# A change to a kernel

A Trainium2 kernel in Tile. Each change is traced through the code before it is run; then its result is given, and at the end why.

## The inputs

From the reference program:

~~~python
D_MODEL = 1024
BATCH = 1
SEQ = 512
DEPTH = 2
HEAD_DIM = 64
D_FF = 2816
ROPE_THETA = 10000.0
NORM_EPS = 1e-6
NEG_INF = -1e30
A_HEADS = 4
A_VDIM = 2 * HEAD_DIM
A_OUT = A_HEADS * A_VDIM
A_QBLOCK = 128
A_SIZES = (2 * A_HEADS * HEAD_DIM, 2 * A_HEADS * HEAD_DIM, A_OUT)
A_COLS = sum(A_SIZES)
B_HEADS = 8
B_DIM = B_HEADS * HEAD_DIM
B_W_RANK = 64
B_A_RANK = 64
B_G_RANK = 128
B_GN_EPS = 64e-5
B_SIZES = (B_DIM, B_DIM, B_DIM, B_W_RANK, B_A_RANK, B_G_RANK)
B_COLS = sum(B_SIZES)
AB_COLS = A_COLS + B_COLS
C_HEADS = 8
C_KV_GROUPS = 2
C_HPG = C_HEADS // C_KV_GROUPS
C_OUT = C_HEADS * HEAD_DIM
C_KVW = C_KV_GROUPS * HEAD_DIM
CMP_BLOCK = 32
CMP_STRIDE = 16
CMP_HIDDEN = 256
SLC_BLOCK = 64
N_SELECT = 16
WINDOW = 512
C_QBLOCK = 64
FORCE_BONUS = 1e4
C_SIZES = (C_OUT, C_KVW, C_KVW, C_KVW, C_KVW, C_KVW, C_KVW, 3 * C_HEADS)
C_COLS = sum(C_SIZES)
D_HEADS = 4
D_QK = 64
D_V = 128
D_OUT = D_HEADS * D_V
D_CHUNK = 64
D_CONV = 4
D_COLS = sum(D_SIZES)
~~~

The reference program's inputs, by name, type and shape:

~~~text
x: float32 [1, 512, 1024]
ffa_norm: float32 [2, 1024]
ffa_gate: float32 [2, 1024, 2816]
ffa_up: float32 [2, 1024, 2816]
ffa_down: float32 [2, 2816, 1024]
mix_norm: float32 [2, 1024]
ffb_norm: float32 [2, 1024]
ffb_gate: float32 [2, 1024, 2816]
ffb_up: float32 [2, 1024, 2816]
ffb_down: float32 [2, 2816, 1024]
ab_w_in: float32 [1, 1024, 3328]
ab_w_out: float32 [1, 1024, 1024]
diff_lam: float32 [1, 4, 64]
diff_subln: float32 [1, 128]
rwkv_mu: float32 [1, 1792]
rwkv_w0: float32 [1, 512]
rwkv_w2: float32 [1, 64, 512]
rwkv_a0: float32 [1, 512]
rwkv_a2: float32 [1, 64, 512]
rwkv_g2: float32 [1, 128, 512]
rwkv_kk: float32 [1, 512]
rwkv_ka: float32 [1, 512]
rwkv_rk: float32 [1, 8, 64]
rwkv_lnw: float32 [1, 512]
rwkv_lnb: float32 [1, 512]
cd_w_in: float32 [1, 1024, 2848]
cd_w_out: float32 [1, 1024, 1024]
nsa_pe_k: float32 [1, 32, 64]
nsa_w1_k: float32 [1, 2048, 256]
nsa_w2_k: float32 [1, 256, 64]
nsa_pe_v: float32 [1, 32, 64]
nsa_w1_v: float32 [1, 2048, 256]
nsa_w2_v: float32 [1, 256, 64]
mlstm_conv_w: float32 [1, 4, 512]
mlstm_conv_b: float32 [1, 512]
mlstm_ig_b: float32 [1, 4]
mlstm_fg_b: float32 [1, 4]
mlstm_norm: float32 [1, 512]
final_norm: float32 [1024]
~~~

## The kernel

This version passes the check below. Parts that the changes do not touch are left out, as marked.

~~~python
import math
from contextlib import ExitStack, contextmanager, nullcontext
import numpy as np
import concourse.bass as bass
import concourse.tile as tile
from concourse import mybir
F32 = mybir.dt.float32
FR = mybir.dt.float32r
BF = mybir.dt.bfloat16
AF = mybir.ActivationFunctionType
ALU = mybir.AluOpType
AX = mybir.AxisListType
P = 128
T = 512
NT = T // P
D = 1024
KD = D // P
DFF = 2816
NF = DFF // P
HF = NF // 2
EPS = 1e-6
NEG = -1e30
LC = 64
NCH = T // LC
EH = math.exp(-0.5)
N_CMP = 31
LEVELS = (2, 4, 8, 16)
def _rope(pos):
    inv = (10000.0 ** (-np.arange(0, 64, 2, dtype=np.float32) / 64)).astype(np.float32)
    ang = np.asarray(pos, np.float32)[:, None] * inv[None, :]
    ang = np.concatenate([ang, ang], axis=-1).astype(np.float32)
    sgn = np.concatenate([-np.ones(32, np.float32), np.ones(32, np.float32)])
    cos, sin = np.cos(ang).T, np.sin(ang).T
    return np.tile(cos, (2, 1)), np.tile(sin, (2, 1)), np.tile(sin * sgn[:, None], (2, 1))
def _pack(parts):
    cols, at = [], {}
    n = 0
    for name, a in parts:
        a = np.asarray(a, np.float32).reshape(P, -1)
        at[name] = (n, a.shape[1])
        n += a.shape[1]
        cols.append(a)
    return np.ascontiguousarray(np.concatenate(cols, axis=1)), at
def _constants():
# ... lines 45 to 55 left out
    rwkv = [
# ... lines 57 to 61 left out
        ("reset", np.tile((np.arange(T) % LC != 0), (P, 1))),
    ]
    end = 16 * np.arange(N_CMP) + 31
    ccos, csin, _ = _rope(end)
# ... lines 66 to 75 left out
CONST = _constants()
HALF = (slice(0, 64), slice(64, 128))
LAM0 = 0.8 - 0.6 * math.exp(-0.3 * 0)
H64 = lambda ap: ap.rearrange("p (c t) -> p c t", t=LC)
BUFS = {
    "": {"raw": 3, "wsp": 3, "tmp": 3},
    "ffn": {"xi": NT, "xn": 2, "g": 2, "u": 2, "hhi": HF, "hlo": HF},
    "m0": {"rkv": 4, "wag": 2, "tr": 4, "pc": 2, "AR": 2, "Sr0": 2, "Sr1": 2, "X": 3, "Y": 2, "w1": 2, "S": 7, "Sq": 2,
           "bonus": 1, "dq": 1, "dk": 1, "sm_m": 4, "sm_e": 2, "smT": 1, "z": 4, "ss": 2, "junk": 1},
    "m1": {"mqk": 4, "og": 4, "pair": 2, "mz": 3, "pe": 2, "pe_raw": 2, "nqs": 2, "nk": 2, "nkl": 2, "nv": 2, "ce": 2, "cst": 2, "nz": 3, "ethi": 2,
           "etlo": 2, "sm_m": 2, "sm_e": 5, "mvt": 1, "junk": 2},
}
BANKS = {"mm": 2, "s": 2, "t": 2, "ov": 1, "ms": 1}
TURNS = ("mm", "s", "t", "ov", "mm", "s", "t", "ms")
STREAMS0 = {"mm": "mm", "pi": "s", "s": "t", "pc": "ov", "py": "ms", "aux": "ms"}
STREAMS1 = {"aux": "ms", **{n: n for n in BANKS}}
AHEAD = {"inv": 200, "chain": 700}
# ... lines 93 to 100 left out
OUT_LAST = ORDER1[-1][0]
SCALE_DVE = ((1, 1), (3, 1))
class Trunk:
    def __init__(self, ctx, tc, a):
        self.tc, self.nc, self.a = tc, tc.nc, a
        nc = self.nc
        pool = lambda name, bufs, **kw: ctx.enter_context(tc.tile_pool(name=name, bufs=bufs, **kw))
# ... lines 108 to 113 left out
        self.ps = pool("ps", 1, space=bass.MemoryType.PSUM)
        self.x, self.vecs = [None] * KD, {}
        self.xw = [None] * KD
        self.rstd = None
        self.table, self.looked_up = None, []
        self.norm_next = True
        arr, at = CONST["main"]
        main = self.cp.tile([P, arr.shape[1]], F32, name="c_main")
        self.main = lambda name: main[:, at[name][0]:at[name][0] + P]
        self.ident, self.ones, self.causal_t = self.main("ident"), self.main("ones"), self.main("causal_t")
        self.load_main = lambda c0, c1: nc.sync.dma_start(main[:, c0:c1], a["c_main"][:, c0:c1])
        self.eps = self.cp.tile([P, 1], F32, name="eps")
        nc.vector.memset(self.eps, EPS)
        self.identb = self.cp.tile([P, P], BF, name="identb")
        self.causal = self.cp.tile([P, 2 * P], BF, name="causal")
    @contextmanager
    def phase(self, name, streams):
        with self.tc.tile_pool(name=name, bufs=1, reuse_waits="tile") as pool:
            self.pool, self.streams, self.turn, self.bufs = pool, streams, 0, BUFS[name]
            yield pool
    def psum(self, stream="mm"):
        if isinstance(self.streams, dict):
            tag = self.streams[stream]
        elif stream == "aux":
            tag = TURNS[-1]
        else:
            tag = self.streams[self.turn % len(self.streams)]
            self.turn += 1
        return self.ps.tile([P, T], F32, name="ps", tag="ps_" + tag, bufs=BANKS[tag])
    def temp(self):
        return self.tmp.tile([P, T], F32, name="t", tag="t")
    def tile(self, name, shape=(P, T), dt=F32):
        return self.pool.tile(list(shape), dt, name=name, bufs=self.bufs.get(name, 1))
    def behind(self, ins, before):
        for b in before:
            self.tc.add_manual_dep(ins.ins, b.ins.name, mybir.DependencyInfo(
                mybir.DependencyClass.NoSync, mybir.DependencyReason.DATA), reason="table")
        return ins
    def act(self, *args, **kw):
        ins = self.nc.scalar.activation(*args, **kw)
        if self.table is not None:
            self.behind(ins, [self.table])
        self.looked_up.append(ins)
    def use_table(self, name):
        load = self.nc.scalar.preload_act_table_set(name)
        self.table = self.behind(load, self.looked_up)
        self.looked_up = []
    def log_exp_table(self):
        self.use_table("natural_log_exp_and_others")
    def load_const(self, pool, name):
        arr, at = CONST[name]
        t = pool.tile([P, arr.shape[1]], F32, name=f"c_{name}")
        self.nc.sync.dma_start(t, self.a[f"c_{name}"])
        return {k: t[:, o:o + n] for k, (o, n) in at.items()}, at
    def load_vectors(self, rows, dma):
        nc = self.nc
        total = sum(n for _, _, n in rows)
        vr = self.tile("vr", (total, P))
# ... lines 172 to 177 left out
        vecs = self.cp.tile([P, total], F32, name="vecs_" + rows[0][0])
        nc.vector.tensor_copy(vecs, p[:, :total])
        n0 = 0
        for name, _, n in rows:
            self.vecs[name] = vecs[:, n0:n0 + n]
            n0 += n
    def late_vectors(self):
# ... lines 185 to 201 left out
        ], self.nc.gpsimd.dma_start)
    def vec(self, name, i):
        return self.vecs[name][:, i:i + 1]
    def mm3(self, out, w, x, start, stop):
        mm = self.nc.tensor.matmul
        mm(out, w[0], x[0], start=start, stop=False)
        mm(out, w[0], x[1], start=False, stop=False)
        mm(out, w[1], x[0], start=False, stop=stop)
    def weights(self, srcs, shape):
        nc = self.nc
        n = shape[0] * shape[1]
        view = lambda t: t[:, :n].rearrange("p (k c) -> p k c", k=shape[0])
        raw = self.raw.tile([P, D], F32, name="wraw")
        if sum(src[1].shape[-1] * src[1].shape[0] for src in srcs) < shape[1] * P:
            nc.gpsimd.memset(raw, 0.0)
        for c, src, *r0 in srcs:
            r0 = r0[0] if r0 else 0
            nc.sync.dma_start(view(raw)[r0:r0 + src.shape[0], :, c:c + src.shape[-1]], src)
        hi = self.wsp.tile([P, D], FR, name="whi")
        lo = self.wsp.tile([P, D], FR, name="wlo")
        nc.scalar.activation(hi[:, :n], raw[:, :n], AF.Copy)
        nc.vector.tensor_sub(lo[:, :n], raw[:, :n], hi[:, :n].bitcast(F32))
        return view(hi), view(lo)
    def column_weights(self, w, *cols):
        if len(cols) == 1 and isinstance(cols[0], int):
            cols = ((0, cols[0], P),)
        return self.weights([(o, w[:, c:c + n].rearrange("(k p) c -> p k c", p=P)) for o, c, n in cols], (KD, P))
    def split_x(self, src, k, scale=None):
        nc = self.nc
        hi = self.xwp.tile([P, T], FR, name="xhi", tag="xhi")
        lo = self.xwp.tile([P, T], FR, name="xlo", tag="xlo")
        if scale is None:
            nc.scalar.activation(hi, src, AF.Copy)
            nc.vector.tensor_sub(lo, src, hi.bitcast(F32))
        else:
            nc.scalar.activation(hi, src, AF.Copy, scale=scale)
            nc.vector.scalar_tensor_tensor(lo, src, scale, hi.bitcast(F32), op0=ALU.mult, op1=ALU.subtract)
        return hi, lo
    def set_x(self, k, xt, norm=None):
        nc = self.nc
        self.x[k], self.norm_next = xt, norm is not None
        if norm is not None:
            self.xw[k] = self.split_x(xt, k, norm(k))
        self.add_square(k)
        if k == KD - 1 and norm is not None:
            self.set_rstd()
    def add_square(self, k):
        nc = self.nc
        sq = self.temp()
        nc.scalar.activation(sq, self.x[k], AF.Square)
        if k == 0:
            self.acc = sq
        else:
            (nc.gpsimd if self.norm_next else nc.vector).tensor_add(self.acc, self.acc, sq)
    def set_rstd(self):
        nc = self.nc
        p = self.psum("aux")
        with self.tc.high_priority(-20):
            nc.tensor.matmul(p, self.ones, self.acc, start=True, stop=True)
        s = self.temp()
        self.act(s, p, AF.Sqrt, bias=self.eps, scale=1.0 / D)
        self.rstd = self.cp.tile([P, T], F32, name="rstd")
        nc.vector.reciprocal(self.rstd, s)
    def load_x(self, norm, first=()):
        nc, a = self.nc, self.a
        self.load_main(0, P)
        xs = [self.tile("xi", (P, D)) for t in range(NT)]
        nc.sync.dma_start(xs[0], a["x"][0, :P, :])
        self.load_vectors([("ffa", a["ffa_norm"].rearrange("l (r p) -> (l r) p", p=P), 16)], nc.sync.dma_start)
        for t in range(1, NT):
            nc.sync.dma_start(xs[t], a["x"][0, t * P:(t + 1) * P, :])
        ps = [self.psum("mm" if k < KD - 1 else "aux") for k in range(KD)]
        for k, p in enumerate(ps):
            for t in range(NT):
                nc.tensor.transpose(p[:, t * P:(t + 1) * P], xs[t][:, k * P:(k + 1) * P], self.ident)
        def keep(k):
            self.x[k] = self.xp.tile([P, T], F32, name="x")
            nc.scalar.activation(self.x[k], ps[k], AF.Copy)
        self.ready = []
        for k, p in enumerate(ps):
            self.xw[k] = self.split_x(p, k, norm(k))
            if k < len(first):
                self.ready.append(self.column_weights(first[k], 0))
                keep(k)
        for k in range(len(first), KD):
            keep(k)
    def after_load(self):
        nc = self.nc
        self.load_main(P, 4 * P)
        for k in range(KD):
            self.add_square(k)
        self.set_rstd()
        nc.vector.tensor_copy(self.identb, self.ident)
        nc.vector.memset(self.causal[:, :P], 0.0)
        nc.vector.tensor_copy(self.causal[:, P:], self.main("causal"))
        self.late_vectors()
    def ffn(self, wg, wu, wd, norm, load=None, out=None):
        nc = self.nc
        with self.phase("ffn", TURNS if load is None else TURNS[:-1]):
            if load is not None:
                self.load_x(load, (wg, wu))
            for half in range(2):
                hs = []
                for i in range(HF):
                    ft = half * HF + i
                    ws = [self.ready.pop(0) if self.ready else self.column_weights(w, ft * P) for w in (wg, wu)]
                    pg, pu = self.psum(), self.psum()
                    cut = KD - 1 if ft == 0 else KD
                    for k0, k1 in ((0, cut), (cut, KD)):
                        for p, w in zip((pg, pu), ws):
                            for k in range(k0, k1):
                                self.mm3(p, (w[0][:, k], w[1][:, k]), self.xw[k], k == 0, k == KD - 1)
                    if self.rstd is None:
                        self.after_load()
                    g = self.tile("g")
                    nc.vector.tensor_mul(g, pg, self.rstd)
                    self.act(g, g, AF.Silu)
                    u = self.tile("u")
                    nc.vector.tensor_mul(u, pu, self.rstd)
                    nc.vector.tensor_mul(u, u, g)
                    hi, lo = self.tile("hhi", dt=FR), self.tile("hlo", dt=FR)
                    nc.scalar.activation(hi, u, AF.Copy)
                    nc.vector.tensor_sub(lo, u, hi.bitcast(F32))
                    hs.append((hi, lo))
                for dp in range(0, KD, 2):
                    pd = [self.psum(), self.psum()]
                    for i0 in range(0, HF, 4):
                        n = min(4, HF - i0)
                        r0 = (half * HF + i0) * P
                        w = self.weights([(0, wd[r0:r0 + n * P, dp * P:dp * P + 256].rearrange(
                            "(k p) c -> p k c", p=P))], (n, 256))
                        for j, p in enumerate(pd):
                            for i in range(n):
                                self.mm3(p, (w[0][:, i, j * P:j * P + P], w[1][:, i, j * P:j * P + P]), hs[i0 + i],
                                         i0 + i == 0, i0 + i == HF - 1)
                    for j, p in enumerate(pd):
                        x = self.x[dp + j]
                        nc.vector.scalar_tensor_tensor(x, p, 0.5, x, op0=ALU.mult, op1=ALU.add)
                        if half:
                            self.set_x(dp + j, x, norm)
                            if out is not None:
                                self.finish_part(dp + j)
            if out is not None:
                self.finish(out)
    def project(self, *cols):
        w = self.column_weights(self.w_in, *cols)
        p = self.psum("mm")
        for k in range(KD):
            self.mm3(p, (w[0][:, k], w[1][:, k]), self.xw[k], k == 0, k == KD - 1)
        return p
    def scaled(self, name, *cols, scale=None):
        p = self.project(*cols)
        t = self.tile(name) if name else self.temp()
        if scale is None:
            self.nc.vector.tensor_mul(t, p, self.rstd)
        else:
            self.nc.vector.scalar_tensor_tensor(t, p, scale, self.rstd, op0=ALU.mult, op1=ALU.mult)
        return t
    def out_project(self, w, rows, outs, last, norm, ring=None):
        nc = self.nc
        os_, ws = [], []
        if ring:
            ohi, olo = [self.tile(ring, (P, 2, T), FR).rearrange("p a t -> p (a t)") for _ in range(2)]
        else:
            ohi = self.wsp.tile([P, D], FR, name="whi")
            olo = self.wsp.tile([P, D], FR, name="wlo")
# ... lines 368 to 375 left out
        for d in range(KD):
# ... lines 377 to 381 left out
            if last:
                self.set_x(d, x, norm)
    def out_project4(self, w, r0, rows, outs, parts, last, norm):
        nc = self.nc
        os_ = list(zip(*[sum(t, []) for t in parts]))
# ... lines 387 to 401 left out
    def rope(self, t, out):
        nc = self.nc
        sw = self.temp()
        for b in range(4):
            nc.sync.dma_start(sw[b * 32:b * 32 + 32, :], t[(b ^ 1) * 32:(b ^ 1) * 32 + 32, :])
        nc.vector.tensor_mul(sw, sw, self.trig["sin"])
        nc.vector.tensor_mul(out, t, self.trig["cos"])
        nc.vector.tensor_add(out, out, sw)
        return out
    def to_tokens(self, t, out, stream, rows=P):
        nc = self.nc
        p = self.psum(stream)
        for i in range(NT):
            nc.tensor.transpose(p[:, i * rows:(i + 1) * rows], t[:rows, i * P:(i + 1) * P], self.ident[:rows, :rows])
        nc.scalar.activation(out, p[:, :NT * rows].rearrange("p (a b) -> p a b", b=rows), AF.Copy)
        return out
    def to_columns(self, toks, stream):
        p = self.psum(stream)
        for i, t in enumerate(toks):
            self.nc.tensor.transpose(p[:, i * P:(i + 1) * P], t, self.ident)
        return p
    def softmax_rows(self, score, G, i, z):
# ... lines 424 to 434 left out
        m = self.tile("sm_m", (P, 4))
        nc.vector.tensor_reduce(m[:, :G], s[:, :G * n].rearrange("p (h t) -> p h t", t=n), AX.X, ALU.max, negate=True)
        e = self.tile("sm_e")
# ... lines 438 to 440 left out
    def transpose_rows(self, e, n, stream):
        nc = self.nc
        p = self.psum(stream)
        for j in range(n):
            nc.tensor.transpose(p[:, j * P:(j + 1) * P], e[:, j * P:(j + 1) * P], self.ident)
        t = self.tile("smT", (P, NT, P))
        nc.vector.tensor_copy(t[:, :n, :].rearrange("p a b -> p (a b)"), p[:, :n * P])
        return t
    def mix0(self, norm):
        a = self.a
        self.w_in, w_out = a["ab_w_in"][0], a["ab_w_out"][0]
        with self.phase("m0", STREAMS0):
# ... lines 453 to 456 left out
            self.dkl = [self.tile("dkl", (P, 2, T), FR)]
# ... lines 458 to 483 left out
    def shifted(self, c0, row, name):
        nc = self.nc
        p = self.project(c0)
        pr = self.tile("pr", (P, T + 1))
        nc.vector.memset(pr[:, 0:1], 0.0)
        nc.vector.tensor_mul(pr[:, 1:], p, self.rstd)
        t = self.temp()
        nc.scalar.activation(t, pr[:, :T], AF.Copy, scale=self.vec("mu", row))
        out = self.tile(name)
        nc.vector.scalar_tensor_tensor(out, pr[:, 1:], self.mu1[:, row:row + 1], t, op0=ALU.mult, op1=ALU.add)
        return out
    def rwkv_low(self):
        nc = self.nc
        self.mu1 = self.tile("mu1", (P, 14))
        nc.vector.tensor_scalar(self.mu1, self.vecs["mu"], -1.0, 1.0, op0=ALU.mult, op1=ALU.add)
        self.gneps = self.tile("gneps", (P, 2))
        nc.vector.memset(self.gneps[:, 0:1], 64e-5)
        nc.vector.memset(self.gneps[:, 1:2], 1e-12)
        wa = self.shifted(6 * T, 12, "wa")
        gl = self.shifted(6 * T + P, 13, "gl")
        self.act(wa[:64, :], wa[:64, :], AF.Tanh)
        self.act(gl, gl, AF.Sigmoid)
        return wa, gl
    def rwkv_in(self, hp):
        return {"in": [self.shifted((3 + i) * T + hp * P, 4 * i + hp, "rkv") for i in range(3)]}
    def rwkv_prep(self, hp, R, low):
        nc = self.nc
        mm = nc.tensor.matmul
# ... lines 512 to 515 left out
        wag = R["wag"] = self.tile("wag", (P, 2, P))
# ... lines 517 to 521 left out
        sig = self.tile("tr")
        self.act(sig, p, AF.Sigmoid, bias=self.vec("w0", hp))
        p = self.psum("pi")
        mm(p, wag[64:, 0, :], wa[64:, :], start=True, stop=True)
        av = self.tile("tr")
        self.act(av, p, AF.Sigmoid, bias=self.vec("a0", hp))
        yield
        self.log_exp_table()
        s = self.tile("tr")
        nc.vector.tensor_tensor_scan(s, K0["reset"], sig, 0.0, ALU.mult, ALU.add)
        end = H64(s)[:, :, LC - 1:LC]
        pc = R["pc"] = self.tile("pc", (P, NCH))
        self.act(pc, end.rearrange("p c o -> p (c o)"), AF.Exp, scale=-EH)
        d = self.tile("tr")
        nc.vector.tensor_sub(H64(d), H64(s), end.to_broadcast([P, NCH, LC]))
        AR = R["AR"] = self.tile("AR", (P, NCH, P))
        BK = R["BK"] = self.tile("BK", (P, NCH, P))
        self.act(s, d, AF.Exp, scale=-EH)
        nc.vector.tensor_mul(AR[:, :, LC:], H64(r), H64(s))
        nc.vector.tensor_sub(sig, d, sig)
        self.act(sig, sig, AF.Exp, scale=-EH)
        self.act(d, d, AF.Exp, scale=EH)
        sq = s
        nc.scalar.activation(sq, k, AF.Square, scale=self.vec("kk", hp))
# ... lines 546 to 548 left out
        self.act(sq, p, AF.Ln, bias=self.gneps[:, 1:2])
        self.act(sq, sq, AF.Exp, scale=-0.5)
# ... lines 551 to 563 left out
        bonus = R["bonus"] = self.tile("bonus")
        nc.vector.tensor_mul(bonus, p, v)
    def rwkv_inverse(self, R):
        nc = self.nc
        mm = nc.tensor.matmul
        K0 = self.k0
        AR, BK = R["AR"], R["BK"]
# ... lines 571 to 574 left out
        for j in range(2):
            Sa.append(self.tile(f"Sa{j}", square))
            Sr.append(self.tile(f"Sr{j}", square))
# ... lines 578 to 587 left out
        A, X, Y = [self.tile(n, square) for n in "AXY"]
# ... lines 589 to 593 left out
        def products(lhs, rhs):
            p = self.psum("pi")
            for c in range(NCH):
                for h in HALF:
                    mm(p[h, c * LC:(c + 1) * LC], lhs[h, c, :], rhs[h, c, :], start=True, stop=True)
            return H64(p)
        for li in range(len(LEVELS)):
            yield
            p = products(A, X)
            W = self.tile("W", square)
            nc.vector.tensor_mul(W, p, bc(K0["lev"][:, li * LC:(li + 1) * LC]))
            p = products(Y, W)
            X2, Y2 = self.tile("X", square), self.tile("Y", square)
            nc.vector.tensor_add(X2, X, p)
            nc.vector.transpose(flat(Y2), flat(X2))
            X, Y = X2, Y2
        lo, hi = [(slice(b, b + 32), slice(64 + b, 96 + b)) for b in (0, 32)]
        half = lambda p, rows: p[rows, :NCH * 32].rearrange("p (c x) -> p c x", x=32)
        yield
        Q = self.tile("W", square)[:, :, :32]
# ... lines 614 to 626 left out
    def rwkv_chain(self, hp, R, low):
        nc = self.nc
        mm = nc.tensor.matmul
# ... lines 630 to 633 left out
        BT = self.tile("BT", (P, NCH, P))
# ... lines 635 to 639 left out
        UV = self.tile("UV", (P, NCH, P))
        vs = self.tile("BV").rearrange("p (m o t) -> p m o t", o=2, t=LC)
# ... lines 642 to 657 left out
        BV = self.tile("BV")
        nc.scalar.activation(BV, p, AF.Copy)
        S, Ss = None, []
        for c in range(NCH):
            w1 = BV[:, c * LC:(c + 1) * LC]
            if S is not None:
# ... lines 664 to 666 left out
                w2 = self.tile("w1", (P, LC))
# ... lines 668 to 674 left out
            if c < NCH - 1:
# ... lines 676 to 678 left out
                S2 = self.tile("S", (P, LC))
# ... lines 680 to 682 left out
                else:
                    sd = self.tile("Sq", (P, LC))
# ... lines 685 to 687 left out
                S = S2
        py = self.psum("py")
# ... lines 690 to 697 left out
        y, q = self.tile("BV"), self.tile("W", (P, NCH, LC)).rearrange("p c x -> p (c x)")
# ... lines 699 to 705 left out
        self.act(q, p, AF.Ln, bias=self.gneps[:, 0:1], scale=1.0 / 64)
        self.act(q, q, AF.Exp, scale=-0.5)
# ... lines 708 to 711 left out
        out = self.tile("ob")
        nc.vector.tensor_mul(out, p, y)
        return out
    def diff_lambda(self):
# ... lines 716 to 719 left out
        ls = self.tile("ls", (P, 2))
# ... lines 721 to 723 left out
        self.nlam = self.tile("nlam", (P, 1))
        nc.vector.tensor_sub(self.nlam, ls[:, 1:2], ls[:, 0:1])
        nc.vector.tensor_scalar(self.nlam, self.nlam, -LAM0, None, op0=ALU.add)
        self.sub8 = self.tile("sub8", (P, 1))
        nc.vector.tensor_scalar(self.sub8, self.vec("subln", 0), 1.0 - LAM0, None, op0=ALU.mult)
    def diff_in(self, h):
# ... lines 730 to 732 left out
        q = self.tile("dq", (P, 2, T), FR)
        for c, rows in enumerate(HALF):
# ... lines 735 to 738 left out
        k, kl = self.tile("dk", (P, 2, T), FR), self.dkl[0]
        for c, rows in enumerate(HALF):
# ... lines 741 to 743 left out
        v = self.to_tokens(self.scaled(None, 2 * T + h * P), self.tile("vtok", (P, NT, P)), "s")
        return q, k, kl, v
    def diff_attend(self, q, k, kl, v):
        nc = self.nc
        mm = nc.tensor.matmul
        on = self.tile("on", (P, NT, P))
        for i in range(NT):
            n = (i + 1) * P
            z = self.tile("z", (P, 2))
            def score(c):
                def emit(out, j, start, stop):
                    mm(out, q[:, c, i * P:n], k[:, c, :n], start=start, stop=False)
                    mm(out, q[:, c, i * P:n], kl[:, c, :n], start=False, stop=stop)
                return emit
# ... lines 758 to 767 left out
            ss = self.tile("ss", (P, 1))
# ... lines 769 to 773 left out
        out = self.tile("oa")
        nc.vector.tensor_scalar(out, p, self.sub8, None, op0=ALU.mult)
        return out
    def mix1(self, norm):
        a = self.a
        self.w_in, w_out = a["cd_w_in"][0], a["cd_w_out"][0]
        with self.phase("m1", STREAMS1):
            self.k1, _ = self.load_const(self.pool, "nsa")
            self.trig, _ = self.load_const(self.pool, "rope")
            N, M = {"q": self.tile("nq", (P, 4, T))}, {}
            N["out"], N["blk"] = self.tile("oc", (P, 4, T)), self.tile("blk", (P, 4, P))
            self.nc.gpsimd.memset(N["blk"], 0.0)
            for step, i in ORDER1:
                with self.tc.high_priority(AHEAD1[step]) if AHEAD1.get(step) else nullcontext():
                    self.mix1_step(step, i, N, M, w_out, norm)
    def mix1_step(self, step, i, N, M, w_out, norm):
# ... lines 790 to 821 left out
        elif step == "outm":
            parts = [self.halves(self.tile("pair", (P, 2, T), FR)) for _ in range(2)], [[self.tile("mqk", dt=FR)] for _ in range(4)]
            self.out_project4(w_out, T, P, [M["om", k] for k in range(4)], parts, OUT_LAST == step, norm)
        else:
            parts = [[self.halves(self.tile(n, shape, FR)) for _ in range(2)]
                     for n, shape in (("nv", (P, NT, 2, 2, 64)), ("nk", (P, 2, T)))]
            self.out_project4(w_out, 0, 64, [N["out"][:, k] for k in range(4)], parts, OUT_LAST == step, norm)
    def halves(self, t):
        names = " ".join("abcd"[:len(t.shape) - 1])
        t = t.rearrange(f"p {names} -> p ({names})")
        return [t[:, :T], t[:, T:]]
    def mix1_gates(self):
        nc, a = self.nc, self.a
        g = self.scaled(None, (0, 1280, 24), (32, 2328, 4), (64, 2332, 4))
        bias = self.tile("gbias", (P, 1))
# ... lines 837 to 839 left out
        gt = self.to_tokens(g, self.tile("gt", (P, NT, 24)), "s", rows=24)
        li, lf = self.temp()[:4, :], self.temp()[:4, :]
        y, b = self.tile("pm", (P, T + 3))[:4, :T], self.tile("dm")[:4, :]
        m = self.tile("fm", (4, T))
# ... lines 844 to 847 left out
        self.act(lf, lf, AF.Exp, scale=-1.0)
        self.act(lf, lf, AF.Ln, bias=1.0)
# ... lines 850 to 855 left out
        ccol = self.to_tokens(li, self.tile("ccol", (P, NT, 4)), "s", rows=4)
        mcol = self.to_tokens(b, self.tile("mcol", (P, NT, 4)), "s", rows=4)
        self.act(mcol, mcol, AF.Exp, scale=-1.0)
        return gt, m, ccol, mcol
    def mlstm_in(self, i):
        nc = self.nc
        p = self.project(1304 + i * P)
        pr = self.tile("pm", (P, T + 3))
        nc.vector.memset(pr[:, :3], 0.0)
        nc.vector.tensor_mul(pr[:, 3:], p, self.rstd)
        t = self.tile("mqk")
        nc.scalar.activation(t, pr[:, :T], AF.Identity, scale=self.vec("cw", i), bias=self.vec("cb", i))
        for j in range(1, 4):
            nc.vector.scalar_tensor_tensor(t, pr[:, j:j + T], self.vec("cw", 4 * j + i), t, op0=ALU.mult, op1=ALU.add)
        return t
    def mlstm_values(self, h):
        v = self.scaled(None, 1816 + h * P)
        vt = self.tile("mvt", (P, NT, P + 1))
        self.nc.vector.memset(vt[:, :, P:], 1.0)
        self.to_tokens(v, vt[:, :, :P], "ms")
        return vt
    def mlstm_head(self, h, gates, qk, vt, og):
        nc = self.nc
        mm = nc.tensor.matmul
        _, m, ccol, mcol = gates
        rows = HALF[h % 2]
        q, k = qk[h // 2][rows], qk[2 + h // 2][rows]
        p = self.psum("ms")
        mm(p, self.ident[:4, h:h + 1].to_broadcast([4, P]), m, start=True, stop=True)
        pm = self.tile("pm", (P, T + 3))[:, :T]
        nc.scalar.activation(pm, p, AF.Copy)
        dm = self.tile("dm")
        nc.vector.tensor_sub(dm.rearrange("p (a b) -> p a b", b=P), pm.rearrange("p (a b) -> p a b", b=P),
                             self.causal_t[:, None, :].to_broadcast([P, NT, P]))
        ws = []
        for r in range(NT):
            s0 = r * P
            if r % 2 == 0:
                pair = self.tile("pair", (P, 2, T))
            w = pair[:, r % 2]
            c = ccol[:, r, h:h + 1]
            self.act(w[:, s0:s0 + P], dm[:, s0:s0 + P], AF.Exp, bias=c, scale=-1.0)
            if r < NT - 1:
                self.act(w[:, s0 + P:], pm[:, s0 + P:], AF.Exp, bias=c, scale=-1.0)
            p = self.psum("ms")
            mm(p[:, s0:], k[:, s0:s0 + P], q[:, s0:], start=True, stop=True)
            nc.vector.scalar_tensor_tensor(w[:, s0:], p[:, s0:], 0.125, w[:, s0:], op0=ALU.mult, op1=ALU.mult)
            ws.append(w)
        hn = self.tile("hn", (P, NT, P))
        z = self.tile("mz", (P, 2, NT))
        for s in range(NT):
            p = self.psum("ms")
            for r in range(s + 1):
                mm(p[:, :P + 1], ws[r][:, s * P:(s + 1) * P], vt[:, r, :], start=r == 0, stop=r == s)
            zs = z[:, 0, s:s + 1]
            nc.scalar.activation(zs, p[:, P:P + 1], AF.Abs)
            nc.vector.tensor_max(zs, zs, mcol[:, s, h:h + 1])
            nc.vector.reciprocal(zs, zs)
            nc.vector.tensor_scalar(hn[:, s, :], p[:, :P], zs, None, op0=ALU.mult)
            junk = self.tile("junk", (P, P))
            nc.scalar.activation(junk, hn[:, s, :], AF.Square, accum_out=z[:, 1, s:s + 1])
        self.act(z[:, 1, :], z[:, 1, :], AF.Ln, bias=self.eps, scale=1.0 / P)
        self.act(z[:, 1, :], z[:, 1, :], AF.Exp, scale=-0.5)
        nc.vector.tensor_mul(hn, hn, z[:, 1, :][:, :, None].to_broadcast([P, NT, P]))
        p = self.to_columns([hn[:, s, :] for s in range(NT)], "ms")
        nc.vector.scalar_tensor_tensor(og, p, self.vec("mn", h), og, op0=ALU.mult, op1=ALU.mult)
        return og
    def compress(self, zts, buf):
# ... lines 924 to 926 left out
        for w_, (zt, side) in enumerate(zip(zts, "kv")):
            z2 = self.tile("pair", (P, 2, T))
# ... lines 929 to 932 left out
            pe = self.tile("pe", (P, 16))
            pr = self.tile("pe_raw", (16, P))
            nc.sync.dma_start(pr, a[f"nsa_pe_{side}"][0].rearrange("(m o) d -> m (o d)", o=2))
            p = self.psum("ms")
            nc.tensor.transpose(p[:, :16], pr, self.ident[:16, :16])
            nc.vector.tensor_copy(pe, p[:, :16])
            for m in range(16):
# ... lines 940 to 943 left out
        for m0 in range(0, 16, 4):
            ws = []
            for w_ in range(2):
                ws.append(self.tile("nkl", (P, 2, T)).rearrange("p g t -> p (g t)").rearrange("p (m c) -> p m c", m=4))
                nc.sync.dma_start(ws[w_], w1[w_][:, m0:m0 + 4, :])
            for m in range(4):
                for w_, rows in enumerate(HALF):
                    nc.tensor.matmul(ph[rows, :2 * P], zs[:, w_, m0 + m].rearrange("p g n -> p (g n)"), ws[w_][:, m, :],
                                     start=m0 + m == 0, stop=m0 + m == 15)
        both = self.tile("hn", (P, NT, P)).rearrange("p a b -> p (a b)")
        hx, hr = both[:, :2 * P], both[:, 2 * P:]
        nc.scalar.activation(hx, ph[:, :2 * P], AF.Copy)
        nc.scalar.activation(hr, ph[:, :2 * P], AF.Square)
        nc.vector.tensor_scalar(hr, hr, 0.044715, 1.0, op0=ALU.mult, op1=ALU.add)
        nc.vector.tensor_mul(hr, hr, hx)
        nc.vector.tensor_scalar(hr, hr, -40.0, None, op0=ALU.max)
        self.act(hr, hr, AF.Exp, scale=-2.0 * math.sqrt(2.0 / math.pi))
        nc.vector.tensor_scalar(hr, hr, 1.0, None, op0=ALU.add)
        nc.vector.reciprocal(hr, hr)
        nc.vector.tensor_mul(hr, hr, hx)
        p = self.psum("ms")
        for i in range(2):
            nc.tensor.transpose(p[:, i * P:(i + 1) * P], hr[:, i * P:(i + 1) * P], self.ident)
        hid = self.tile("hid", (P, 2, 2, 64))
        nc.vector.tensor_copy(hid.rearrange("p i w c -> p (i w c)"), p[:, :2 * P])
        return hid
    def nsa_compress(self, N):
        nc, a = self.nc, self.a
        mm = nc.tensor.matmul
        w2 = self.tile("w2", (P, 2, 3, 64))
        nc.sync.dma_start(w2[:, :, 0, :], a["nsa_w2_k"][0].rearrange("(i p) d -> p i d", p=P))
        nc.sync.dma_start(w2[:, :, 2, :], a["nsa_w2_v"][0].rearrange("(i p) d -> p i d", p=P))
        nc.vector.tensor_scalar(w2[:, :, 1, :32], w2[:, :, 0, 32:], -1.0, None, op0=ALU.mult)
        nc.vector.tensor_copy(w2[:, :, 1, 32:], w2[:, :, 0, :32])
        hid = N["c"][:, :, 0]
        p = self.psum("ms")
        for w_ in range(2):
            for g in range(2):
                for i in range(2):
                    mm(p[64 * g:64 * g + 64, w_ * 32:w_ * 32 + N_CMP], w2[:, i, w_, :], hid[:, i, g * 32:g * 32 + N_CMP],
                       start=i == 0, stop=i == 1)
        kcmp = self.tile("kcmp", (P, 2, N_CMP))
        nc.vector.tensor_mul(kcmp[:, 0, :], p[:, :N_CMP], self.k1["ccos"][:, :N_CMP])
        nc.vector.tensor_mul(kcmp[:, 1, :], p[:, 32:32 + N_CMP], self.k1["csin"][:, :N_CMP])
        nc.vector.tensor_add(kcmp[:, 0, :], kcmp[:, 0, :], kcmp[:, 1, :])
        hid = N["c"][:, :, 1]
        p = self.psum("ms")
        for h in range(4):
            for g in range(2):
                for i in range(2):
                    mm(p[32 * h:32 * h + N_CMP, g * 64:g * 64 + 64], hid[:, i, g * 32:g * 32 + N_CMP], w2[:, i, 2, :],
                       start=i == 0, stop=i == 1, tile_position=(0, 32 * h))
        vcmp = self.tile("vcmp", (P, 2, 2, 64), FR)
        nc.vector.memset(vcmp.bitcast(F32), 0.0)
        for h in range(4):
            r = slice(32 * h, 32 * h + N_CMP)
            self.stack_parts(vcmp[r], p[r, :P].rearrange("p (g e) -> p g e", g=2))
        N["kcmp"], N["vcmp"] = kcmp, vcmp
    def stack_parts(self, out, p):
        self.nc.scalar.activation(out[..., 0, :], p, AF.Copy)
        self.nc.vector.tensor_sub(out[..., 1, :], p, out[..., 0, :].bitcast(F32))
    def split_rows(self, p, name, shape):
        hi, lo = [self.tile(name + n, shape, FR) for n in ("hi", "lo")]
        self.nc.scalar.activation(hi, p, AF.Copy)
        self.nc.vector.tensor_sub(lo, p, hi.bitcast(F32))
        return hi, lo
    def nsa_values(self, t):
        p = self.psum("t")
        for i in range(NT):
            self.nc.tensor.transpose(p[:, i * P:(i + 1) * P], t[:, i * P:(i + 1) * P], self.ident)
        v = self.tile("nv", (P, NT, 2, 2, 64), FR)
        self.stack_parts(v, p.rearrange("p (a g d) -> p a g d", a=NT, g=2))
        return v
    def nsa_keys(self, t):
# ... lines 1018 to 1021 left out
        k, lo = self.tile("nk", (P, 2, T), FR), self.tile("nkl", (P, 2, T), FR)
        for g, rows in enumerate(HALF):
# ... lines 1024 to 1029 left out
    def nsa_queries(self, N, i, g):
        nc = self.nc
        q = N["q"][HALF[g], :, i * P:(i + 1) * P]
        out = self.tile("nqs", (P, 4, P), FR)
        nc.scalar.activation(out[HALF[g]], q, AF.Copy)
        nc.vector.tensor_sub(out[HALF[1 - g]], q, out[HALF[g]].bitcast(F32))
        return out
    def nsa_rows(self, N, i):
        nc = self.nc
        mm = nc.tensor.matmul
# ... lines 1040 to 1052 left out
    def nsa_selected(self, N, b, i, g, q, po):
        nc = self.nc
        mm = nc.tensor.matmul
# ... lines 1056 to 1058 left out
        G = max(1, NT // (i + 1))
        es = []
        for h in range(0, 4, G):
            hh = 4 * g + h
            z = self.tile("nz", (P, 4))[:, :G]
            def score(out, j, start, stop):
                mm(out, q[:, h + j, :], k[:, g, :n], start=start, stop=False)
                mm(out, q[:, h + j, :], kl[:, g, :n], start=False, stop=stop)
# ... lines 1067 to 1083 left out
    def nsa_compressed(self, N, i):
        nc = self.nc
        mm = nc.tensor.matmul
        q, kcmp, blk = N["q"], N["kcmp"], N["blk"]
        gi = N["gates"][:, i, :].rearrange("p (h b) -> p h b", b=3)
        cols = slice(i * P, (i + 1) * P)
        e = self.tile("ce", (P, 8, N_CMP))
# ... lines 1091 to 1097 left out
        st = self.tile("cst", (P, 2, 8))
        nc.vector.tensor_reduce(st[:, 0, :], e, AX.X, ALU.max)
        nc.vector.tensor_sub(e, e, st[:, 0, :][:, :, None].to_broadcast([P, 8, N_CMP]))
        self.act(e, e, AF.Exp)
        nc.vector.tensor_reduce(st[:, 1, :], e, AX.X, ALU.add)
        nc.vector.reciprocal(st[:, 1, :], st[:, 1, :])
        nc.vector.tensor_mul(st[:, 1, :], st[:, 1, :], gi[:, :, 0])
        nc.vector.tensor_mul(e, e, bc(self.k1["cmul"]))
        parts = []
        for g in range(2):
            flat = blk.rearrange("p h n -> p (h n)")
            diag = bass.AP(tensor=flat.tensor, offset=flat.offset, ap=[flat.ap[0], [P + 32, 4], [1, N_CMP]])
            nc.vector.tensor_mul(diag, e[:, 4 * g:4 * g + 4],
                                 st[:, 1, 4 * g:4 * g + 4][:, :, None].to_broadcast([P, 4, N_CMP]))
            p = self.psum("t")
            for h in range(4):
                nc.tensor.transpose(p[:, h * P:(h + 1) * P], blk[:, h, :], self.ident)
            parts.append(self.split_rows(p, "et", (P, T)))
        return parts
    def finish_part(self, k):
        nc = self.nc
        if k == 0:
            self.xo = self.tile("xo", (P, NT, D))
        xn = self.tile("xn")
        nc.scalar.activation(xn, self.x[k], AF.Copy, scale=self.vec("fin", k))
        p = self.psum()
        for t in range(NT):
            nc.tensor.transpose(p[:, t * P:(t + 1) * P], xn[:, t * P:(t + 1) * P], self.ident)
        nc.vector.tensor_copy(self.xo[:, :, k * P:(k + 1) * P], p.rearrange("p (t f) -> p t f", t=NT))
    def finish(self, out):
        nc = self.nc
        p = self.psum("aux")
        for t in range(NT):
            nc.tensor.matmul(p[:, t:t + 1], self.acc[:, t * P:(t + 1) * P], self.ones[:, :1], start=True, stop=True)
        r = self.tile("fr", (P, NT))
        self.act(r, p[:, :NT], AF.Sqrt, bias=self.eps, scale=1.0 / D)
        nc.vector.reciprocal(r, r)
        for t in range(NT):
            xt = self.xo[:, t, :]
            if t == 2:
                nc.scalar.activation(xt, xt, AF.Copy, scale=r[:, t:t + 1])
            else:
                nc.vector.tensor_scalar(xt, xt, r[:, t:t + 1], None, op0=ALU.mult)
            nc.sync.dma_start(out[0, t * P:(t + 1) * P, :], xt)
def tile_trunk(tc, a, out):
    with ExitStack() as ctx:
        tr = Trunk(ctx, tc, a)
        norm = lambda name, layer: (lambda k: tr.vec(name, KD * layer + k))
        for layer in range(2):
            tr.ffn(a["ffa_gate"][layer], a["ffa_up"][layer], a["ffa_down"][layer], norm("mix", layer),
                   norm("ffa", 0) if layer == 0 else None)
            (tr.mix0, tr.mix1)[layer](norm("ffb", layer))
            tr.ffn(a["ffb_gate"][layer], a["ffb_up"][layer], a["ffb_down"][layer], norm("ffa", 1) if layer == 0 else None,
                   out=out if layer == 1 else None)
_INS = ['x', 'ffa_norm', 'ffa_gate', 'ffa_up', 'ffa_down', 'mix_norm', 'ffb_norm', 'ffb_gate', 'ffb_up', 'ffb_down',
        'ab_w_in', 'ab_w_out', 'diff_lam', 'diff_subln',
# ... lines 1154 to 1156 left out
_OUTS = [((1, 512, 1024), 'float32')]
def kernel(**inputs):
# ... lines 1159 to 1166 left out
    for name, a in given.items():
        arrays[f"in_{name}_dram"] = a
        aps[name] = nc.dram_tensor(f"in_{name}_dram", a.shape, _mybir.dt.from_np(a.dtype), kind="ExternalInput").ap()
    (shape, dtype), = _OUTS
    out = nc.dram_tensor("out_0_dram", shape, _mybir.dt.from_np(np.dtype(dtype)), kind="ExternalOutput").ap()
# ... lines 1172 to 1176 left out
~~~

## The check

Each version is built for the chip and then run in the instruction-level simulator with its race detector on. The run must end, and the outputs must be finite and agree with the reference within bounds. A version can fail by a data race, a semaphore race, a deadlock, NaN or inf, wrong values, a read of memory that it has not written, or a refusal by the build. The simulator fills memory that was never written with NaN and refuses most reads of bytes that still belong to an earlier tile. Tile gives a tile its slot at its first write; tiles of one tag take their slots in the order in which the code first writes them, while other ready work may be reordered; a deadlock over slots is found when the kernel is built.

## Change 1, to the kernel above

~~~diff
--- before.py
+++ after.py
@@ -79,11 +79,11 @@
 H64 = lambda ap: ap.rearrange("p (c t) -> p c t", t=LC)
 BUFS = {
     "": {"raw": 3, "wsp": 3, "tmp": 3},
-    "ffn": {"xi": NT, "xn": 2, "g": 2, "u": 2, "hhi": HF, "hlo": HF},
+    "ffn": {"xi": NT, "xn": 2, "fr": 2, "g": 2, "u": 2, "hhi": HF, "hlo": HF},
     "m0": {"rkv": 4, "wag": 2, "tr": 4, "pc": 2, "AR": 2, "Sr0": 2, "Sr1": 2, "X": 3, "Y": 2, "w1": 2, "S": 7, "Sq": 2,
            "bonus": 1, "dq": 1, "dk": 1, "sm_m": 4, "sm_e": 2, "smT": 1, "z": 4, "ss": 2, "junk": 1},
     "m1": {"mqk": 4, "og": 4, "pair": 2, "mz": 3, "pe": 2, "pe_raw": 2, "nqs": 2, "nk": 2, "nkl": 2, "nv": 2, "ce": 2, "cst": 2, "nz": 3, "ethi": 2,
-           "etlo": 2, "sm_m": 2, "sm_e": 5, "mvt": 1, "junk": 2},
+           "etlo": 2, "sm_m": 2, "sm_e": 5, "mvt": 1},
 }
 BANKS = {"mm": 2, "s": 2, "t": 2, "ov": 1, "ms": 1}
 TURNS = ("mm", "s", "t", "ov", "mm", "s", "t", "ms")
@@ -252,11 +252,11 @@
         if k == 0:
             self.acc = sq
         else:
-            (nc.gpsimd if self.norm_next else nc.vector).tensor_add(self.acc, self.acc, sq)
+            (nc.gpsimd if self.norm_next and self.rstd is not None else nc.vector).tensor_add(self.acc, self.acc, sq)
     def set_rstd(self):
         nc = self.nc
         p = self.psum("aux")
-        with self.tc.high_priority(-20):
+        with self.tc.high_priority(-70):
             nc.tensor.matmul(p, self.ones, self.acc, start=True, stop=True)
         s = self.temp()
         self.act(s, p, AF.Sqrt, bias=self.eps, scale=1.0 / D)
@@ -276,7 +276,10 @@
                 nc.tensor.transpose(p[:, t * P:(t + 1) * P], xs[t][:, k * P:(k + 1) * P], self.ident)
         def keep(k):
             self.x[k] = self.xp.tile([P, T], F32, name="x")
-            nc.scalar.activation(self.x[k], ps[k], AF.Copy)
+            if k % 2:
+                nc.vector.tensor_copy(self.x[k], ps[k])
+            else:
+                nc.scalar.activation(self.x[k], ps[k], AF.Copy)
         self.ready = []
         for k, p in enumerate(ps):
             self.xw[k] = self.split_x(p, k, norm(k))
@@ -324,6 +327,9 @@
                     nc.vector.tensor_sub(lo, u, hi.bitcast(F32))
                     hs.append((hi, lo))
                 for dp in range(0, KD, 2):
+                    if out is not None and half and dp == KD - 2:
+                        self.last_down(wd, dp, hs, out)
+                        continue
                     pd = [self.psum(), self.psum()]
                     for i0 in range(0, HF, 4):
                         n = min(4, HF - i0)
@@ -340,9 +346,29 @@
                         if half:
                             self.set_x(dp + j, x, norm)
                             if out is not None:
-                                self.finish_part(dp + j)
-            if out is not None:
-                self.finish(out)
+                                self.finish_part(dp + j, range(NT))
+    def last_down(self, wd, dp, hs, out):
+        nc = self.nc
+        ws = []
+        for i0 in range(0, HF, 4):
+            n = min(4, HF - i0)
+            r0 = (HF + i0) * P
+            ws.append(self.weights([(0, wd[r0:r0 + n * P, dp * P:dp * P + 256].rearrange("(k p) c -> p k c", p=P))], (n, 256)))
+        for th in range(2):
+            cols, tiles = slice(256 * th, 256 * th + 256), range(2 * th, 2 * th + 2)
+            pd = [self.psum()[:, :256] for _ in range(2)]
+            for i in range(HF):
+                w, h = ws[i // 4], [t[:, cols] for t in hs[i]]
+                for j, p in enumerate(pd):
+                    self.mm3(p, (w[0][:, i % 4, j * P:j * P + P], w[1][:, i % 4, j * P:j * P + P]), h, i == 0, i == HF - 1)
+            for j, p in enumerate(pd):
+                x = self.x[dp + j][:, cols]
+                nc.vector.scalar_tensor_tensor(x, p, 0.5, x, op0=ALU.mult, op1=ALU.add)
+                sq = self.temp()[:, :256]
+                nc.scalar.activation(sq, x, AF.Square)
+                nc.vector.tensor_add(self.acc[:, cols], self.acc[:, cols], sq)
+                self.finish_part(dp + j, tiles)
+            self.finish(out, tiles)
     def project(self, *cols):
         w = self.column_weights(self.w_in, *cols)
         p = self.psum("mm")
@@ -878,8 +904,15 @@
         nc = self.nc
         mm = nc.tensor.matmul
         _, m, ccol, mcol = gates
-        rows = HALF[h % 2]
+        rows, other = HALF[h % 2], HALF[1 - h % 2]
         q, k = qk[h // 2][rows], qk[2 + h // 2][rows]
+        ks = self.tile("nqs", (P, 4, P), FR).rearrange("p h q -> p (h q)")
+        qh, ql = self.tile("mqh", dt=FR), self.tile("mql", dt=FR)
+        nc.scalar.activation(ks[rows], k, AF.Copy)
+        nc.vector.tensor_sub(ks[other], k, ks[rows].bitcast(F32))
+        for r in HALF:
+            nc.scalar.activation(qh[r], q, AF.Copy)
+            nc.vector.tensor_sub(ql[r], q, qh[rows].bitcast(F32))
         p = self.psum("ms")
         mm(p, self.ident[:4, h:h + 1].to_broadcast([4, P]), m, start=True, stop=True)
         pm = self.tile("pm", (P, T + 3))[:, :T]
@@ -898,7 +931,8 @@
             if r < NT - 1:
                 self.act(w[:, s0 + P:], pm[:, s0 + P:], AF.Exp, bias=c, scale=-1.0)
             p = self.psum("ms")
-            mm(p[:, s0:], k[:, s0:s0 + P], q[:, s0:], start=True, stop=True)
+            mm(p[:, s0:], ks[:, s0:s0 + P], qh[:, s0:], start=True, stop=False)
+            mm(p[:, s0:], ks[:, s0:s0 + P], ql[:, s0:], start=False, stop=True)
             nc.vector.scalar_tensor_tensor(w[:, s0:], p[:, s0:], 0.125, w[:, s0:], op0=ALU.mult, op1=ALU.mult)
             ws.append(w)
         hn = self.tile("hn", (P, NT, P))
@@ -912,8 +946,7 @@
             nc.vector.tensor_max(zs, zs, mcol[:, s, h:h + 1])
             nc.vector.reciprocal(zs, zs)
             nc.vector.tensor_scalar(hn[:, s, :], p[:, :P], zs, None, op0=ALU.mult)
-            junk = self.tile("junk", (P, P))
-            nc.scalar.activation(junk, hn[:, s, :], AF.Square, accum_out=z[:, 1, s:s + 1])
+            nc.scalar.activation(p[:, :P], hn[:, s, :], AF.Square, accum_out=z[:, 1, s:s + 1])
         self.act(z[:, 1, :], z[:, 1, :], AF.Ln, bias=self.eps, scale=1.0 / P)
         self.act(z[:, 1, :], z[:, 1, :], AF.Exp, scale=-0.5)
         nc.vector.tensor_mul(hn, hn, z[:, 1, :][:, :, None].to_broadcast([P, NT, P]))
@@ -964,13 +997,13 @@
         p = self.psum("ms")
         for i in range(2):
             nc.tensor.transpose(p[:, i * P:(i + 1) * P], hr[:, i * P:(i + 1) * P], self.ident)
-        hid = self.tile("hid", (P, 2, 2, 64))
+        hid = self.tile("mvt", (P, NT, P + 1)).rearrange("p a b -> p (a b)")[:, :256].rearrange("p (i w c) -> p i w c", i=2, w=2)
         nc.vector.tensor_copy(hid.rearrange("p i w c -> p (i w c)"), p[:, :2 * P])
         return hid
     def nsa_compress(self, N):
         nc, a = self.nc, self.a
         mm = nc.tensor.matmul
-        w2 = self.tile("w2", (P, 2, 3, 64))
+        w2 = self.tile("dm").rearrange("p (i w d) -> p i w d", i=2, w=4)
         nc.sync.dma_start(w2[:, :, 0, :], a["nsa_w2_k"][0].rearrange("(i p) d -> p i d", p=P))
         nc.sync.dma_start(w2[:, :, 2, :], a["nsa_w2_v"][0].rearrange("(i p) d -> p i d", p=P))
         nc.vector.tensor_scalar(w2[:, :, 1, :32], w2[:, :, 0, 32:], -1.0, None, op0=ALU.mult)
@@ -1114,30 +1147,33 @@
                 nc.tensor.transpose(p[:, h * P:(h + 1) * P], blk[:, h, :], self.ident)
             parts.append(self.split_rows(p, "et", (P, T)))
         return parts
-    def finish_part(self, k):
+    def finish_part(self, k, tiles):
         nc = self.nc
         if k == 0:
             self.xo = self.tile("xo", (P, NT, D))
         xn = self.tile("xn")
-        nc.scalar.activation(xn, self.x[k], AF.Copy, scale=self.vec("fin", k))
+        cols = slice(tiles[0] * P, (tiles[-1] + 1) * P)
+        nc.scalar.activation(xn[:, cols], self.x[k][:, cols], AF.Copy, scale=self.vec("fin", k))
         p = self.psum()
-        for t in range(NT):
+        for t in tiles:
             nc.tensor.transpose(p[:, t * P:(t + 1) * P], xn[:, t * P:(t + 1) * P], self.ident)
-        nc.vector.tensor_copy(self.xo[:, :, k * P:(k + 1) * P], p.rearrange("p (t f) -> p t f", t=NT))
-    def finish(self, out):
+        nc.vector.tensor_copy(self.xo[:, tiles[0]:tiles[-1] + 1, k * P:(k + 1) * P],
+                              p[:, cols].rearrange("p (t f) -> p t f", f=P))
+    def finish(self, out, tiles):
         nc = self.nc
         p = self.psum("aux")
-        for t in range(NT):
-            nc.tensor.matmul(p[:, t:t + 1], self.acc[:, t * P:(t + 1) * P], self.ones[:, :1], start=True, stop=True)
-        r = self.tile("fr", (P, NT))
-        self.act(r, p[:, :NT], AF.Sqrt, bias=self.eps, scale=1.0 / D)
+        n = len(tiles)
+        for i, t in enumerate(tiles):
+            nc.tensor.matmul(p[:, i:i + 1], self.acc[:, t * P:(t + 1) * P], self.ones[:, :1], start=True, stop=True)
+        r = self.tile("fr", (P, NT))[:, :n]
+        self.act(r, p[:, :n], AF.Sqrt, bias=self.eps, scale=1.0 / D)
         nc.vector.reciprocal(r, r)
-        for t in range(NT):
+        for i, t in enumerate(tiles):
             xt = self.xo[:, t, :]
-            if t == 2:
-                nc.scalar.activation(xt, xt, AF.Copy, scale=r[:, t:t + 1])
+            if i % 2:
+                nc.scalar.activation(xt, xt, AF.Copy, scale=r[:, i:i + 1])
             else:
-                nc.vector.tensor_scalar(xt, xt, r[:, t:t + 1], None, op0=ALU.mult)
+                nc.vector.tensor_scalar(xt, xt, r[:, i:i + 1], None, op0=ALU.mult)
             nc.sync.dma_start(out[0, t * P:(t + 1) * P, :], xt)
 def tile_trunk(tc, a, out):
     with ExitStack() as ctx:
~~~

### Trace

1. Hunks in order.
- BUFS: "fr" gets 2 slots in ffn; "junk" leaves m1.
- add_square: the add moves to VectorE while `self.rstd` is None.
- set_rstd: priority -20 becomes -70.
- keep: odd k copied from PSUM by VectorE.
- ffn: the final ffn, half 1, dp = 6 goes to the new `last_down`; `finish` moves there.
- last_down: three `weights` calls ("wraw", "whi", "wlo"), PSUM by TURNS, "t" temps, `self.acc`, `self.x[6]`, `self.x[7]`.
- mlstm_head: new FR tiles `ks` (tag "nqs"), `qh`, `ql`; the score becomes two matmuls; the Square output goes to `p[:, :P]`.
- compress: `hid` moves to tag "mvt" (1 slot).
- nsa_compress: `w2` moves to tag "dm" (1 slot).
- finish_part and finish take `tiles`.

2. add_square, priority, keep. `after_load` runs while `self.rstd is None`, so these eight adds go to VectorE, SBUF in and out. `tensor_copy(self.x[k], ps[k])` has one PSUM input and an fp32 SBUF output, which is legal. Dependencies come from the tiles, so priority only shifts the schedule.

3. last_down weights. HF = 11, so i0 = 0, 4, 8 with n = 4, 4, 3, and r0 = 1408, 1920, 2432. The last row is 2432 + 384 = 2816 = DFF. The memset test gives 256·128 < 256·128, false, and the DMA covers `[:, :n]`. Can three live whi/wlo pairs deadlock? `"wsp": 3` gives three slots per name if `__init__` uses it as the pool's bufs; that line is left out. All three pairs stay live through both `th` trips, and no later `weights` call exists in the final ffn. Three fit in three. `w[0][:, i % 4, ...]` at i = 10 is ws[2], index 2 < 3.

4. PSUM turns in the final ffn. `load is None`, so the streams are TURNS (8 entries). Each half uses 22 turns for pg/pu. Half 0 adds 8, giving 30; half 1 reaches 52. Each dp of half 1 uses 2 + 2 = 4, so dp = 6 starts at turn 64, index 0.
- th = 0: pd = mm, s; finish_part = t, ov; finish "aux" = ms.
- th = 1: turn 68, pd = mm, s; finish_part = t, ms; then aux = ms again.
"ms" has one bank. The finish_part tile there is released by the `tensor_copy` into `self.xo`, which needs only its transposes. The aux matmuls follow. No cycle. Each pd is its own tile, so the interleaved j = 0/1 groups sit in different banks, each opened by `i == 0`.

5. The temp ring. `self.acc = sq` at k = 0 holds one of the 3 "t" slots until the last finish. Each `sq` in last_down is released after its `tensor_add`, leaving two rotating slots. Only `[:, :256]` of `sq` is written and read. No wait closes on acc's slot.

6. Values of the tail. For dp = 0, 2, 4, `set_x` adds the squares of k = 0..5 over all 512 columns. last_down adds k = 6, 7 for cols 0:256 at th = 0, then `finish` reads `self.acc[:, t*P:(t+1)*P]` for t = 0, 1, which is complete. th = 1 does 256:512 and t = 2, 3. norm is None here, so the skipped `set_x` would have set no rstd. `finish_part(6, range(2, 4))` gives cols 256:512, transposes into `p[:, 256:512]`, and copies to `xo[:, 2:4, 768:896]` as shape (P, 2, 128). Rows t of `xo` have all eight k blocks before scaling. In finish, `p[:, 0:1]` and `p[:, 1:2]` are single start/stop matmuls; `first_mm` clears bits and not data, as the Trainium skill page "PSUM — Partial Sum Buffer" states. `r[:, :2]` is written before use. The tail computes the same result.

7. mlstm split, h = 0: rows = 0:64, other = 64:128. `ks[0:64]` = hi(k), `ks[64:128]` = k − hi(k); all 128 × 512 written. `qh` holds hi(q) on both halves and `ql` holds q − hi(q) on both. The contraction over 128 partitions gives ks·qh = khi·qhi + klo·qhi and ks·ql = khi·qlo + klo·qlo, in sum k·q. Both inputs of `tensor_sub(ql[r], q, qh[rows]...)` start at `rows`; both of `tensor_sub(ks[other], k, ks[rows]...)` too. For h = 1, r runs 0:64 first, and `tensor_sub(ql[0:64], q, qh[64:128])` is traced before `activation(qh[64:128], ...)`.

8. That last point needs the loop run by hand. For h odd, rows = HALF[1] = 64:128. Trip r = HALF[0]: `nc.scalar.activation(qh[r], q, AF.Copy)` writes `qh[0:64]`. Then `nc.vector.tensor_sub(ql[r], q, qh[rows].bitcast(F32))` reads `qh[64:128]`. Who wrote those bytes under this tile? Only trip r = HALF[1] does, later in program order, so its write is ordered after this read as a write-after-read. The tile got its slot at the write of `qh[0:64]`; partitions 64:128 still hold the previous head's `qh` ("mqh" has 1 slot) or other earlier contents. For h even, trip r = HALF[0] writes `qh[0:64]` = `qh[rows]` first, so heads 0 and 2 are clean. D_HEADS = 4 and `HALF[h % 2]` mean heads 1 and 3 take the bad path. The simulator refuses most reads of bytes of an earlier tile, this `tensor_sub`'s among them; if the bytes were never written they hold NaN. This happens on every schedule.

9. Square into PSUM. `p[:, :P]` is overwritten after `tensor_scalar(hn[:, s, :], p[:, :P], ...)`, since it reads `hn[:, s, :]`; the write is fp32 from ScalarE, legal. The next `psum("ms")` group opens with `start=r == 0`. Harmless.

10. `hid` on "mvt". `"mvt": 1`. `hid` is kept as `N["c"]` until nsa_compress reads it. If `mlstm_values` is traced between compress and nsa_compress, its tile waits on hid's release, and if `vt` is live across compress, hid waits on the head. Either could close a cycle through the single "ms" bank. ORDER1 and those mix1_step lines are left out, so this is not settled. The view takes 256 of 516 columns, all written by the copy of `p[:, :2*P]`.

11. `w2` on "dm". The view is (P, 2, 4, 64) = 512 columns; w = 0, 1, 2 are written and read, w = 3 is untouched. mix1_gates puts `b` on "dm" and reads it within the step by `to_tokens`; mlstm_head's `dm` dies within the head. Each lifetime ends inside its step. "nqs" (2 slots) likewise holds `ks` for one head.

12. Space in m1. Added: mqh and mql, 4096 B. Removed: junk 2 × 512, hid 1024, w2 1536, together 3584 B. Net +512 B per partition; ffn gains one small "fr" slot. The total cannot be formed.

13. Weighing. A slot deadlock on "mvt" or a space refusal would come first, at build, but neither is shown by the printed lines. The read of `qh[64:128]` before its write in heads 1 and 3 is certain on every schedule. With one "mqh" slot, head 1 following head 0 finds head 0's bytes there, which the simulator refuses. The forecast is a read of memory not written by the tile.

Verdict before the run: it reads memory that it has not written, or goes out of bounds (chance of passing: 3 in 100).

### Result

The version read memory that it had not written, or went out of bounds.

~~~text
RuntimeError: Attempt to read data for sbuf tensor mqh_13616 (id: 1932) accessed memory that's potentially conflicting with
  - mqh_13217 (line 146, 
~~~

## Trying a fix

Step 8 found this fault: the message names mqh_13616, a tile of the one-slot tag "mqh", in conflict with the earlier mqh_13217; the message is cut there. A repair must write `qh[rows]` before either `tensor_sub` into `ql` reads it. Visiting `rows` first, then `other`, supplies that for both parities.

~~~diff
--- before.py
+++ after.py
@@ -911,5 +911,5 @@
         nc.scalar.activation(ks[rows], k, AF.Copy)
         nc.vector.tensor_sub(ks[other], k, ks[rows].bitcast(F32))
-        for r in HALF:
+        for r in (rows, other):
             nc.scalar.activation(qh[r], q, AF.Copy)
             nc.vector.tensor_sub(ql[r], q, qh[rows].bitcast(F32))
~~~

With `rows` first, `qh[rows]` is written in the same trip that reads it, and the second trip reads it again after that write. Even heads keep their old order; no tile, byte or instruction is added. The `ks` lines already write before they read. The build of the failing version ended before this message, so space and slots likely hold. The remaining risk is a second fault behind the first, in the tail or in the borrowed "mvt" and "dm" slots. Chance of passing: 85 in 100.

The patched version passed the check.

The run confirms that writing `qh[rows]` first removes the refused read, and that the outputs agree with the reference within bounds; the patched version was not run on a chip. The patch cures the fault and gives up no part of the change. Both `HALF` slices are still filled, and only the order of the two trips changes, for odd heads alone. The `ks` lines need no such repair. The other hunks passed together, and none was tested alone.

## Why change 1 failed

The rule is that most reads of a tile's bytes, this `tensor_sub`'s among them, may come only after that same tile has written them; a slot handed on still holds the earlier tile's bytes. It comes from the check, which refuses such a read. "mqh" is absent from `BUFS`, so `self.bufs.get(name, 1)` gives it one slot. That decides whose bytes the early read meets; with more slots the read would still come before this tile's write. Before the change, the score matmul took `q` and `k` straight from `qk` on `rows`, with no split tile to fill.

A chip would be harmed too (not run): in an odd head `ql[0:64]` would hold q minus a stale high part, and that enters the second score matmul against `ks`.

The trace in hindsight. Step 8 decided it, by running the loop for an odd head; step 13 chose the stale-tile refusal, which the message confirms. One count in step 2 is false: `after_load` calls `add_square` eight times, but k = 0 only sets `self.acc = sq`, so seven adds go to VectorE, not eight; the forecast does not rest on it. The run reached the simulator, so the build found no slot deadlock on "mvt" (step 10) or on the three weight pairs (step 3) and refused nothing for space (step 12); the patched version keeps those lines unchanged. Steps 3 and 5 rested on the left-out lines of `__init__`, step 10 on the left-out ORDER1 and `mix1_step` lines, and step 13's head order on the same lines. The trace named no second fault, and the patched version showed none.

To carry over. When a loop over partition halves writes `t[r]` but reads a fixed half `t[rows]` that depends on the head's parity, run it by hand for both parities and check that every read of the fixed half comes after its write, whether that write is in the loop or before it.
